# A change to a kernel

A Trainium2 kernel in raw Bass. Each change is traced through the code before it is run; then its result is given, and at the end why.

## The inputs

From the reference program:

~~~python
D_MODEL = 1024
BATCH = 1
SEQ = 512
DEPTH = 2
GRID_W = 64
CTX_LEN = 256
N_MIXERS = 3
DN_ALPHA = (2 * DEPTH) ** 0.25
DN_BETA = (8 * DEPTH) ** -0.25
LN_EPS = 1e-5
RK_HEAD = 64
RK_HEADS = D_MODEL // RK_HEAD
RK_DECAY_LORA = 64
RK_ICLR_LORA = 64
RK_GATE_LORA = 128
RK_DECAY_SCALE = math.exp(-0.5)
RK_GN_EPS = 64e-5
POOL_WINDOWS = (2, 4, 8, 16)
POOL_GROUP = D_MODEL // len(POOL_WINDOWS)
GDN_HEAD = 128
GDN_HEADS = D_MODEL // GDN_HEAD
GDN_CONV = 4
GDN_CHUNK = 64
GDN_NORM_EPS = 1e-6
GDN_IN = 4 * D_MODEL + 4 * GDN_HEADS
D_FF = 2816
N_EXPERTS = 8
TOP_K = 2
D_FF_EXPERT = 1408
N_RWKV_LAYERS = len(range(0, DEPTH, N_MIXERS))
N_POOL_LAYERS = len(range(1, DEPTH, N_MIXERS))
N_GDN_LAYERS = len(range(2, DEPTH, N_MIXERS))
N_DENSE_LAYERS = len(range(0, DEPTH, 2))
N_MOE_LAYERS = len(range(1, DEPTH, 2))
DEPTH_2 = 1
HEAD_DIM = 64
MIX_WIDTH = D_MODEL
WIDTH_A = MIX_WIDTH // 2
WIDTH_B = MIX_WIDTH - WIDTH_A
N_HEADS_A = WIDTH_A // HEAD_DIM
CONV_WIDTH = 3
def setup_inputs(seed=0):
    out = dict(first_inputs(seed))
    for name, value in second_inputs(seed + 1).items():
        if name != "x":
            out[name + "_2"] = value
    return out
def setup_inputs(seed=0):
    import zlib
    import numpy as np
    out = dict(_drawn_inputs(seed))
    spreads = {}
    factors = {'ctx': 5.675,
     'c_ctx': 5.844,
     'rk_w1': 3.408,
     'rk_w2': 3.507,
     'rk_k_k': 6.218,
     'rk_lnx_g': 3.09,
     'rk_lnx_b': 8.0,
     'moe_router_b': 5.662,
     'norm1_g_2': 3.198,
     'q_norm_a_2': 8.0,
     'k_norm_a_2': 8.0,
     'q_norm_b_2': 8.0,
     'k_norm_b_2': 8.0,
     'lambda_q1_2': 3.799,
     'lambda_k1_2': 3.555,
     'lambda_q2_2': 4.277,
     'lambda_k2_2': 3.64,
     'conv_b_2': 5.056}
    for name, (base, spread) in spreads.items():
        noise = np.random.default_rng([zlib.crc32(name.encode()), seed]).standard_normal(out[name].shape)
        drawn = base * np.exp(spread * noise) if base else spread * noise
        out[name] = jnp.asarray(drawn.astype(out[name].dtype))
    for name, factor in factors.items():
        out[name] = (out[name] * factor).astype(out[name].dtype)
    return out
~~~

## The kernel

This version passes the check below. Parts that the changes do not touch are left out, as marked.

~~~python
from contextlib import ExitStack
import numpy as np
from concourse import mybir
from concourse.bass import AP, IndirectOffsetOnAxis, ds
F32 = mybir.dt.float32
I32 = mybir.dt.int32
F32R = mybir.dt.float32r
ALU = mybir.AluOpType
ACT = mybir.ActivationFunctionType
AX = mybir.AxisListType.X
P = 128
D = 1024
KT = D // P
SEQ = 512
CTX = 256
TOK = CTX + SEQ
HALF = TOK // 2
BANK = 512
FF = 2816
FT = FF // P
NE = 8
FE = 1408
ET = FE // P
TT = SEQ // P
ITEMS = 2 * SEQ // P + NE - 1
HCOL, YCOL = 176, 256
ALPHA = float((2 * 2) ** 0.25)
# ... lines 28 to 36 left out
SLOTS = 3
# ... lines 38 to 41 left out
COLS = {}
# ... lines 43 to 49 left out
CONST = {}
# ... lines 51 to 57 left out
class Marks:
    def __init__(self, sem, names, first=0):
        self.sem, self.names, self.next, self.first = sem, list(names), 0, first
        assert len(set(self.names)) == len(self.names)
    def at(self, name, it=0):
# ... lines 63 to 71 left out
class Ring:
    def __init__(self, nc, ctx):
        self.all = ctx.enter_context(nc.sbuf_tensor("w_ring", [P, SLOTS * SLOT], F32))
        self.buf = [self.all[:, s * SLOT:(s + 1) * SLOT] for s in range(SLOTS)]
        self.loaded = [ctx.enter_context(nc.semaphore(f"w_loaded{s}")) for s in range(SLOTS)]
        self.used = [ctx.enter_context(nc.semaphore(f"w_used{s}")) for s in range(SLOTS)]
        self.drained = [ctx.enter_context(nc.semaphore(f"ps_drained{s}")) for s in range(SLOTS)]
        self.rounded = [ctx.enter_context(nc.semaphore(f"w_rounded{s}")) for s in range(SLOTS)]
        self.split = [ctx.enter_context(nc.semaphore(f"w_split{s}")) for s in range(SLOTS)]
        self.splits = [0] * SLOTS
        self.fills = [0] * SLOTS
        self.drains = [0] * SLOTS
    def used_at(self, s, k):
        return self.fills[s] + k + 2
    def drained_at(self, s, k):
        return self.drains[s] + k + 2
    def end(self, n, drains_per_chunk=1):
        for s in range(SLOTS):
            k = n // SLOTS + (s < n % SLOTS)
            self.fills[s] += k
            self.drains[s] += k * drains_per_chunk
class Split:
    def __init__(self, nc, ctx, ring, name, width):
        self.nc, self.ring, self.width = nc, ring, width
        hi, lo = (ctx.enter_context(nc.sbuf_tensor(f"sb_{q}_{name}", [P, SLOTS, width], F32R)) for q in ("hi", "lo"))
        self.hi, self.lo = ([t[:, s, :] for s in range(SLOTS)] for t in (hi, lo))
    def leading(self, act, s, trip):
        act.wait_ge(self.ring.loaded[s], (self.ring.fills[s] + trip + 1) * 16)
        self.nc.scalar.activation(self.hi[s], self.ring.buf[s][:, 0:self.width], ACT.Copy).then_inc(
            self.ring.rounded[s], 1)
    def rest(self, dve, s, trip):
        dve.wait_ge(self.ring.rounded[s], self.ring.splits[s] + trip + 1)
        w = self.ring.buf[s][:, 0:self.width]
        self.nc.vector.tensor_tensor(self.lo[s], w, self.hi[s].bitcast(F32), ALU.subtract).then_inc(self.ring.split[s], 1)
    def project(self, pe, ps, n, m_tiles, k_tiles, hi, lo):
        ring = self.ring
        def body(s, trip, c):
            pe.wait_ge(ring.split[s], ring.splits[s] + trip + 1)
            pe.wait_ge(ring.drained[s], ring.drained_at(s, trip - 1))
            for m in range(m_tiles):
                out = ps[:, 2 * s + m, :]
                for k in range(k_tiles):
                    at = (k * m_tiles + m) * P
                    w_hi = self.hi[s][:, at:at + P]
                    w_lo = self.lo[s][:, at:at + P]
                    pe.matmul(out, w_hi, lo(k), start=(k == 0), stop=False)
                    pe.matmul(out, w_lo, hi(k), start=False, stop=False)
                    last = pe.matmul(out, w_hi, hi(k), start=False, stop=(k == k_tiles - 1))
            last.then_inc(ring.used[s], 1)
        over_chunks(pe, n, body)
    def end(self, n):
# ... lines 123 to 128 stand in the diff
def over_chunks(eng, n, body):
    trips = n // SLOTS
    if trips:
        with eng.Fori(0, trips) as i:
            for s in range(SLOTS):
                body(s, i, i * SLOTS + s)
    for s in range(n % SLOTS):
        body(s, trips, trips * SLOTS + s)
def load_chunks(sp, ring, src, n, width):
    def body(s, trip, c):
        sp.wait_ge(ring.used[s], ring.used_at(s, trip - 1))
        sp.dma_start(ring.buf[s][:, 0:width], src[ds(c, 1), :, :].rearrange("a p n -> (a p) n")).then_inc(
            ring.loaded[s], 16)
    over_chunks(sp, n, body)
def project(pe, ring, ps, n, m_tiles, k_tiles, moving, width=BANK, between=None):
    def body(s, trip, c):
        pe.wait_ge(ring.loaded[s], (ring.fills[s] + trip + 1) * 16)
        pe.wait_ge(ring.drained[s], ring.drained_at(s, trip - 1))
        for m in range(m_tiles):
            for k in range(k_tiles):
                at = (k * m_tiles + m) * P
                last = pe.matmul(ps[:, 2 * s + m, 0:width], ring.buf[s][:, at:at + P], moving(k),
                                 start=(k == 0), stop=(k == k_tiles - 1))
        last.then_inc(ring.used[s], 1)
    over_chunks(pe, n, body)
class Kernel:
    def __init__(self, nc, A):
        self.nc, self.A = nc, A
        self.ctx = ExitStack()
        self.held = []
    def sb(self, ctx, name, *shape):
# ... lines 160 to 165 stand in the diff
        sem = self.nc.alloc_semaphore(name=name)
        self.held.append(sem)
        return sem
    def give_back(self):
        self.nc.clear_and_free_semaphores(self.held)
        self.nc.all_engine_barrier()
        self.held = []
    def col(self, name, i=0, n=1):
        a = COLS[name][0] + i
        return self.par[:, a:a + n]
# ... lines 176 to 178 left out
    def build(self):
        nc = self.nc
        with self.ctx:
            ctx = self.ctx
# ... lines 183 to 185 left out
            self.mod = self.sb(ctx, "mod", 3, 48, 2)
            self.tiny = self.sb(ctx, "tiny", 8)
            self.cs = self.sb(ctx, "c_silu", 3, KT, 2)
            self.ps = ctx.enter_context(nc.psum_tensor("ps", [P, 8, BANK], F32))
# ... lines 190 to 193 left out
            self.s_hi, self.s_lo, self.parted = self.sem("parts_leading"), self.sem("parts_rest"), 0
# ... lines 195 to 220 left out
    def opening(self, h, xx, xk, xv, xr, TW, TA, TG, s_wr):
        nc, A, ring, ps, mod = self.nc, self.A, self.ring, self.ps, self.mod
        S, V, G = nc.scalar, nc.vector, nc.gpsimd
# ... lines 224 to 238 left out
        with ExitStack() as st:
# ... lines 240 to 243 left out
            AW = [h[:, :, :].rearrange("p k n -> p (k n)")[:, i * 2048:(i + 1) * 2048] for i in range(3)]
# ... lines 245 to 462 left out
        nc, A, ring, ps = self.nc, self.A, self.ring, self.ps
        V, S, G = nc.vector, nc.scalar, nc.gpsimd
# ... lines 465 to 670 left out
                            pool.wait_ge(f_pe.sem, f_pe.at("norm", p))
# ... lines 672 to 934 left out
                                act.wait_ge(f_pool.sem, f_pool.at("A", p - 1))
# ... lines 936 to 1104 left out
    def residual(self, name, src, n, m_tiles, k_tiles, moving, layer, gate, alpha, load_x=None, parts=False):
        with ExitStack() as st:
            split = None
            if parts:
                split = Split(self.nc, st, self.ring, name, m_tiles * k_tiles * P)
                split.whole = [moving(k) for k in range(k_tiles)]
                split.x_hi, split.x_lo = (st.enter_context(self.nc.sbuf_tensor(f"sb_{name}_{q}", [P, k_tiles, SEQ], F32R))
# ... lines 1112 to 1119 left out
        nc, ring, ps, X = self.nc, self.ring, self.ps, self.X
        T = X if alpha is None else self.T
        V = nc.vector
        width = m_tiles * k_tiles * P
# ... lines 1124 to 1127 left out
            def _(sp):
                if load_x is not None:
                    sp.dma_start(X[:, :, :], load_x).then_inc(s_x, 16)
                load_chunks(sp, ring, src, n, width)
            @block.tensor
            def _(pe):
                if split:
                    pe.wait_ge(self.s_lo, self.parted + k_tiles)
                    split.project(pe, ps, n, m_tiles, k_tiles, lambda k: split.x_hi[:, k, :], lambda k: split.x_lo[:, k, :])
                else:
                    project(pe, ring, ps, n, m_tiles, k_tiles, moving)
# ... lines 1139 to 1175 left out
        H = self.H
# ... lines 1177 to 1183 left out
    def norm(self, name, src, gamma, beta, layer, scale, shift, center=True):
        nc, ps, X, H, mod = self.nc, self.ps, self.X, self.H, self.mod
        V, S = nc.vector, nc.scalar
# ... lines 1187 to 1192 left out
        with ExitStack() as st:
            SQ, R = self.sb(st, name + "sq", KT, SEQ), self.sb(st, name + "r", SEQ)
            gs = self.sb(st, name + "gs", KT)
            with nc.Block() as block:
# ... lines 1197 to 1207 left out
                def _(act):
# ... lines 1209 to 1215 left out
                    if center:
                        for k in tiles:
                            act.wait_ge(dve_m.sem, dve_m.at(f"n{k}"))
                            S.activation(X[:, k, :], src[:, k, :], ACT.Identity, bias=beta[:, k:k + 1],
                                         scale=gamma[:, k:k + 1]).then_inc(*act_m.did(f"x{k}"))
                @block.vector
                def _(dve):
                    if center:
                        dve.wait_ge(pe_m.sem, pe_m.at("mean"))
                        for k in tiles:
                            V.tensor_tensor(src[:, k, :], src[:, k, :], ps[:, 6, :], ALU.subtract).then_inc(
                                *dve_m.did(f"c{k}"))
                    else:
                        V.tensor_tensor(gs[:, :], gamma, mod[:, layer, scale:scale + KT, 0], ALU.mult).then_inc(
# ... lines 1230 to 1236 left out
                    for k in tiles:
# ... lines 1238 to 1241 left out
                        V.tensor_scalar(H[:, k, :], X[:, k, :] if center else H[:, k, :],
                                        mod[:, layer, scale + k, 0:1] if center else gs[:, k:k + 1],
                                        mod[:, layer, shift + k, 0:1], ALU.mult, ALU.add).then_inc(*dve_m.did(f"h{k}"))
    def rwkv_out(self):
        self.residual("wo", self.A["w_o"], 4, 2, KT, lambda k: self.B0[:, k, :], 0, 16, ALPHA, load_x=self.A["xT"], parts=True)
        self.norm("ln00", self.T, self.col("lng", 0, 8), self.col("lnb", 0, 8), 0, 32, 24)
    def ffn(self):
        nc, A, ring, ps, H, X, mod = self.nc, self.A, self.ring, self.ps, self.H, self.X, self.mod
        S, V = nc.scalar, nc.vector
        silu_m = [self.sem(f"ffn_silu{s}") for s in range(SLOTS)]
        s_zero = self.sem("rows_zeroed")
        s_aw = [self.sem(f"ada_later_in{i}") for i in range(2)]
        s_ada, s_asum, s_mod, s_scaled = (self.sem(f"ffn_{q}") for q in ("ada_scaled", "ada_summed", "ada_added", "x_scaled"))
        NB, UP = 24, 16
# ... lines 1256 to 1262 stand in the diff
                    if j:
                        sp.wait_ge(s_ada, KT * (j - 1) + 4 * half + 4)
                    sp.dma_start(AW[half], A["w_ada"][NB + 2 * j + half]).then_inc(s_aw[half], 16)
            def ada_scale(dve, j):
                if j >= 2:
                    dve.wait_ge(s_asum, j - 1)
                for kt in range(KT):
                    if kt % 4 == 0:
                        dve.wait_ge(s_aw[kt // 4], 16 * (j + 1))
                    w, scale = AW[kt // 4][:, kt % 4 * BANK:kt % 4 * BANK + BANK], self.cs[:, 1 + j // 12, kt, 0:1]
                    if kt == 0:
                        V.tensor_scalar(ACC[:, j % 2, :], w, scale, None, ALU.mult).then_inc(s_ada, 1)
                    else:
                        dve.wait_ge(s_ada, KT * j + kt)
                        V.scalar_tensor_tensor(out=ACC[:, j % 2, :], in0=w, scalar=scale, in1=ACC[:, j % 2, :], op0=ALU.mult,
                                               op1=ALU.add).then_inc(s_ada, 1)
            def ada_sum(pe, j):
# ... lines 1280 to 1282 left out
                for n in range(4):
                    last = pe.matmul(ps[:, 6 + j % 2, 2 * n:2 * n + 2], ACC[:, j % 2, n * P:(n + 1) * P], self.con("ones", 0, 2),
                                     start=True, stop=True)
                last.then_inc(s_asum, 1)
            def ada_add(dve, j):
                layer, at = 1 + j // 12, 4 * (j % 12)
# ... lines 1289 to 1307 stand in the diff
                        pool.dma_start(self.A["x_rows"][ds(i * P, P), :], self.A["zeros"][:, 0:D]).then_inc(s_zero, 16)
                    with pool.Fori(NE, ITEMS) as i:
                        pool.dma_start(self.A["y_rows"][ds(i * P, P), :], self.A["zeros"][:, 0:D]).then_inc(s_zero, 16)
                    pool.wait_ge(s_zero, 16 * (ITEMS + 2 + ITEMS - NE))
# ... lines 1312 to 1395 stand in the diff
        R, WIDE = SEQ // GRID_W, GRID_W + 2 * PADW
        s_w, s_pe, s_a, s_g = (self.sem(f"pool_{q}") for q in ("w", "done", "scaled", "gate"))
        dve_m = self.marks("pool_dve", ["zero", "pad", "s2", "s4", "s8", "s16", "mean0", "mean1", "mean2", "mean3", "pooled", "gps"])
        Q = self.B0
        with ExitStack() as st:
            pads = [self.sb(st, f"pad{i}", KT, R, WIDE) for i in range(2)]
            gps = self.sb(st, "gps", KT)
            with nc.Block() as block:
                @block.sync
                def _(sp):
                    sp.dma_start(ring.buf[0][:, 0:2048], self.A["w_pool"]).then_inc(s_w, 16)
                @block.scalar
                def _(act):
                    nc.scalar.activation(T[:, :, :], X[:, :, :], ACT.Copy, scale=ALPHA).then_inc(s_a, 1)
# ... lines 1410 to 1421 left out
                def _(dve):
# ... lines 1423 to 1433 left out
                    for i, (lo, back, ahead) in enumerate(((1, 1, 0), (2, 1, 1), (4, 2, 2), (8, 4, 4))):
                        a, b = pads[i % 2], pads[(i + 1) % 2]
                        hi = WIDE - ahead - (0, 1, 2, 4)[i]
# ... lines 1437 to 1474 left out
        nc, A, ps, H = self.nc, self.A, self.ps, self.H
        V, S = nc.vector, nc.scalar
# ... lines 1477 to 1493 left out
            before, steps = self.sb(st, "before", P), self.sb(st, "steps", 4 + ITEMS)
# ... lines 1495 to 1499 left out
                def _(sp):
                    sp.dma_start(rw[:, :], A["w_router"]).then_inc(s_w, 16)
                    sp.dma_start(rb[:, :], A["router_b"].broadcast_to([P, NE])).then_inc(s_w, 16)
                    sp.dma_start(low[:, :], A["tie_mask"].broadcast_to([P, NE * NE])).then_inc(s_w, 16)
                    sp.dma_start(before[:, :], A["before"]).then_inc(s_w, 16)
                    sp.dma_start(steps[:, :], A["steps"].broadcast_to([P, 4 + ITEMS])).then_inc(s_w, 16)
# ... lines 1506 to 1603 left out
                    V.tensor_tensor(end[:, :], start[:, :], nt[:, :], ALU.add).then_inc(*dve_m.did("end"))
# ... lines 1605 to 1639 left out
    def experts(self):
        nc, A, ring, ps = self.nc, self.A, self.ring, self.ps
        V, S = nc.vector, nc.scalar
        UP, DOWN = FE // HCOL, D // YCOL
# ... lines 1644 to 1648 left out
        RAW = 2 * SLOTS
        loaded = [self.sem(f"moe_w_loaded{r}") for r in range(RAW)]
# ... lines 1651 to 1663 left out
        with ExitStack() as st:
            def parted(name, *shape):
                return (st.enter_context(nc.sbuf_tensor(f"sb_{name}_{q}", [P, *shape], F32R)) for q in ("hi", "lo"))
            XI = self.sb(st, "x_in", D)
            G, HR = self.sb(st, "esilu", 2, HCOL), self.sb(st, "hid_rows", FE)
# ... lines 1669 to 1760 left out
                    def leading(c, i):
                        s, at = slot_at(c, i)
                        r, n = raw_at(c, i)
                        act.wait_ge(loaded[r], (n + 1) * 16)
                        S.activation(WH[:, s, :], raw[r], ACT.Copy).then_inc(rounded[s], 1)
# ... lines 1766 to 1805 left out
                    def rest(c, i, between=None):
                        s, at = slot_at(c, i)
                        dve.wait_ge(rounded[s], at + 1)
                        if between is not None:
                            rest_of(c, i, slice(0, SLOT // 2))
                            between()
                        rest_of(c, i, slice(SLOT // 2 if between is not None else 0, SLOT)).then_inc(parts[s], 1)
# ... lines 1813 to 1862 left out
        nc, A, ps, T, X = self.nc, self.A, self.ps, self.T, self.X
        V, S = nc.vector, nc.scalar
# ... lines 1865 to 1870 left out
            def _(pool):
                for t in range(TT):
                    for c, buf in enumerate((YA, YB)):
                        nc.gpsimd.indirect_dma_start(
                            self.token_rows(buf, t), None, A["y_rows"],
                            IndirectOffsetOnAxis(ap=self.row_at[:, t, c:c + 1], axis=0)).then_inc(s_in[t], 16)
            @block.scalar
            def _(act):
                S.activation(T[:, :, :], X[:, :, :], ACT.Copy, scale=ALPHA).then_inc(s_t, 1)
            @block.tensor
            def _(pe):
                for t in range(TT):
                    pe.wait_ge(dve_m.sem, dve_m.at(f"b{t}"))
                    for m in range(KT):
                        last = pe.transpose(ps[:, m, t * P:(t + 1) * P], YA[:, 2 * t + m // 4, (m % 4) * P:(m % 4 + 1) * P],
                                            self.con("id"))
                        if t == TT - 1:
                            last.then_inc(s_pe, 1)
# ... lines 1889 to 1903 left out
        nc, A, ring, ps, X, T, H, mod = self.nc, self.A, self.ring, self.ps, self.X, self.T, self.H, self.mod
        V, S = nc.vector, nc.scalar
# ... lines 1906 to 1919 left out
            def _(act):
                self.nc.scalar.activation(self.X[:, :, :], self.T[:, :, :], ACT.Copy).then_inc(s, 1)
    def qkv(self, QK, VV, lam):
        nc, A, ring, ps, H = self.nc, self.A, self.ring, self.ps, self.H
        V, S = nc.vector, nc.scalar
# ... lines 1925 to 1935 left out
                def _(sp):
                    sp.dma_start(tab[0:33, :], A["bias_table"]).then_inc(s_b[0], 16)
                    sp.dma_start(oh[0:33, :], A["bucket_onehot"]).then_inc(s_b[0], 16)
                    load_chunks(sp, ring, A["w_qk"], 8, 2 * KT * P)
                    sp.wait_ge(s_b[2], 2)
                    sp.dma_start(A["bias_rows"], row[0:12, :]).then_inc(s_b[3], 16)
                    sp.wait_ge(s_b[3], 16)
# ... lines 1943 to 1960 left out
                    def body(s, trip, c):
                        act.wait_ge(ring.used[s], ring.used_at(s, trip))
                        S.activation(QK[:, ds(2 * c, 2), :], ps[:, 2 * s:2 * s + 2, :], ACT.Copy).then_inc(ring.drained[s], 1)
# ... lines 1964 to 1976 left out
                def _(sp):
                    load_chunks(sp, ring, A["w_v"], NV, 4 * BANK)
                    sp.dma_start(sums[:, :, :], A["head_sums"]).then_inc(s_sel, 16)
                    sp.dma_start(spread[0:32, :, :], A["head_spread"]).then_inc(s_sel, 16)
# ... lines 1981 to 2029 left out
    def heads(self, QK, VV, lam, O):
        nc, ps = self.nc, self.ps
        V, S, G = nc.vector, nc.scalar, nc.gpsimd
        GW = SEQ + (TT - 1) * P
        units = [(t, kind, q) for t in range(TT) for kind in (1, 0) for q in range(TT)]
        U, HUGE = len(units), 3.0e38
        LAG_TURN, LAG_PV, LAG_SUM = 2, 3, 5
# ... lines 2037 to 2039 left out
        steps = range(U + LAG_SUM + 4)
# ... lines 2041 to 2060 left out
        with ExitStack() as st:
# ... lines 2062 to 2073 left out
            with nc.Block() as block:
                @block.sync
                def _(sp):
                    for t in range(TT):
                        if t >= 2:
                            sp.wait_ge(dve_m.sem, dve_m.at(f"b{last_of(t - 2, 0)}.1"))
                        for i, head in ((2, t + 8), (0, 2 * t), (1, 2 * t + 1)):
                            sp.dma_start(GT2[t % 2][:, i, :], self.toeplitz(head, GW)).then_inc(s_g[t % 2], 16)
# ... lines 2082 to 2155 left out
                def _(act):
                    for n in steps:
                        (t, kind, q), (t2, kind2, q2), (t3, kind3, q3) = due(n, 0), due(n, LAG_TURN), due(n, LAG_PV)
                        if t is not None:
                            if n >= 3:
                                act.wait_ge(pe_m.sem, pe_m.at(f"t{n - 3}"))
                            for h in range(2):
                                act.wait_ge(dve_m.sem, dve_m.at(f"b{n}.{h}"))
                                S.activation(PR[:, 2 * (n % 3) + h, :], SC[:, 2 * (n % 2) + h, :], ACT.Exp, bias=low[:, n, h:h + 1],
                                             scale=-1.0, accum_out=sums[:, n, h:h + 1]).then_inc(*act_m.did(f"e{n}.{h}"))
# ... lines 2166 to 2180 left out
                        if (kind5, q5) == (1, 3):
                            act.wait_ge(pe_m.sem, pe_m.at(f"sub{t5}"))
                            S.activation(R[:, :], ps[:, OUTB, :], ACT.Sqrt, bias=self.tiny[:, 2:3], scale=1.0 / P).then_inc(
                                *act_m.did(f"root{t5}"))
                @block.vector
                def _(dve):
# ... lines 2187 to 2196 left out
                    for n in steps:
# ... lines 2198 to 2227 left out
                        if (kind7, q7) == (1, 3):
# ... lines 2229 to 2231 left out
                            dve.wait_ge(dve_m.sem, dve_m.at(f"obn{t7}"))
                            V.tensor_scalar(O[:, t7 + 4, :], ON[:, 0, :], self.col("sub"), 1.0 - LAMBDA_INIT, ALU.mult,
                                            ALU.mult).then_inc(*dve_m.did(f"obg{t7}"))
    def toeplitz(self, head, width):
        a = self.A["bias_rows"]
# ... lines 2237 to 2243 stand in the diff
        cv = [self.sem(f"conv{s}") for s in range(SLOTS)]
        hid = [self.sem(f"conv_hid{s}") for s in range(SLOTS)]
# ... lines 2246 to 2274 stand in the diff
                        pool.sem_inc(q, 1)
# ... lines 2276 to 2302 stand in the diff
                        for n, tap in enumerate((0, 2)):
                            dve.wait_ge(cv[s], trip * 6 + 2 * n + 3)
                            for m in range(2):
# ... lines 2306 to 2323 stand in the diff
        m // width, P, (k // P) * width)
def _cols(v):
    return np.asarray(v).reshape(-1, P).T
def _constants():
    c = np.zeros((P, NCONST), np.float32)
    def put(name, a):
        lo, hi = CONST[name]
        c[:, lo:hi] = a.reshape(P, hi - lo)
# ... lines 2332 to 2354 left out
def _layout(z):
    g = {k: np.asarray(v) for k, v in z.items()}
    par = np.zeros((P, NCOL), np.float32)
    def put(name, a):
        lo, hi = COLS[name]
# ... lines 2360 to 2389 left out
    def side(x, y):
# ... lines 2391 to 2404 left out
    up = np.stack([g["moe_w1"][0], g["moe_w3"][0]], 2).reshape(NE, KT, P, 2, FE // HCOL, HCOL)
# ... lines 2406 to 2420 left out
    up = g["w_up_2"][0]
# ... lines 2422 to 2446 left out
    A = {n: nc.dram_tensor(n, a.shape, mybir.dt.from_np(a.dtype), kind="ExternalInput").ap()
         for n, a in arrays.items()}
# ... lines 2449 to 2454 left out
~~~

## The check

Each version is built for the chip and then run in the instruction-level simulator with its race detector on. The run must end, and the outputs must be finite and agree with the reference within bounds. A version can fail by a data race, a semaphore race, a deadlock, NaN or inf, wrong values, a read of memory that it has not written, or a refusal by the build. The simulator fills memory that was never written with NaN and refuses most reads of bytes that still belong to an earlier tile.

## Change 1, to the kernel above

~~~diff
--- before.py
+++ after.py
@@ -123,6 +123,72 @@
         for s in range(SLOTS):
             self.ring.splits[s] += n // SLOTS + (s < n % SLOTS)
         self.ring.end(n)
+class Stream:
+    UP, DOWN, EARLY, HALF = FT, KT, 9, FT // 2
+    def __init__(self, kernel, ctx, name):
+        self.nc, self.ring, self.name = kernel.nc, kernel.ring, name
+        self.hi, self.lo = ([ctx.enter_context(self.nc.sbuf_tensor(f"sb_{q}_{name}{i}", [P, 2 * KT * P], F32R)) for i in range(2)]
+                            for q in ("hi", "lo"))
+        self.w_hi, self.w_lo, self.half, self.x_hi, self.x_lo = (
+            kernel.sem(f"{name}_{q}") for q in ("weights_leading", "weights_rest", "half_used", "hidden_leading", "hidden_rest"))
+    def where(self, item):
+        if item < self.UP:
+            return item, 0, 2 * KT * P
+        return self.UP + (item - self.UP) // 2, (item - self.UP) % 2 * self.HALF * P, self.HALF * P
+    def chunk_used(self, eng, n):
+        eng.wait_ge(self.ring.used[n % SLOTS], self.ring.used_at(n % SLOTS, n // SLOTS))
+    def leading(self, act, item):
+        n, at, width = self.where(item)
+        before = item - 2
+        if 0 <= before:
+            if before >= self.UP and (before - self.UP) % 2 == 0:
+                act.wait_ge(self.half, (before - self.UP) // 2 + 1)
+            else:
+                self.chunk_used(act, self.where(before)[0])
+        act.wait_ge(self.ring.loaded[n % SLOTS], (self.ring.fills[n % SLOTS] + n // SLOTS + 1) * 16)
+        self.nc.scalar.activation(self.hi[item % 2][:, 0:width], self.ring.buf[n % SLOTS][:, at:at + width], ACT.Copy).then_inc(
+            self.w_hi, 1)
+    def rest(self, dve, item):
+        n, at, width = self.where(item)
+        dve.wait_ge(self.w_hi, item + 1)
+        self.nc.vector.tensor_tensor(self.lo[item % 2][:, 0:width], self.ring.buf[n % SLOTS][:, at:at + width],
+                                     self.hi[item % 2][:, 0:width].bitcast(F32), ALU.subtract).then_inc(self.w_lo, 1)
+    def up(self, pe, ps, n, hi, lo):
+        ring, s, w_hi, w_lo = self.ring, n % SLOTS, self.hi[n % 2], self.lo[n % 2]
+        pe.wait_ge(self.w_lo, n + 1)
+        pe.wait_ge(ring.drained[s], ring.drained_at(s, n // SLOTS - 1))
+        for m in range(2):
+            out = ps[:, 2 * s + m, :]
+            for k in range(KT):
+                at = (2 * k + m) * P
+                pe.matmul(out, w_hi[:, at:at + P], lo(k), start=(k == 0), stop=False)
+                pe.matmul(out, w_lo[:, at:at + P], hi(k), start=False, stop=False)
+                last = pe.matmul(out, w_hi[:, at:at + P], hi(k), start=False, stop=(k == KT - 1))
+        last.then_inc(ring.used[s], 1)
+    def down(self, pe, ps, c, hi, lo):
+        ring, n = self.ring, self.UP + c
+        s = n % SLOTS
+        out = ps[:, 2 * s, :]
+        pe.wait_ge(ring.drained[s], ring.drained_at(s, n // SLOTS - 1))
+        for b in range(2):
+            item = self.UP + 2 * c + b
+            w_hi, w_lo = self.hi[item % 2], self.lo[item % 2]
+            pe.wait_ge(self.w_lo, item + 1)
+            for i in range(self.HALF):
+                k, at = b * self.HALF + i, i * P
+                if c == 0:
+                    pe.wait_ge(self.x_lo, k + 1)
+                pe.matmul(out, w_hi[:, at:at + P], lo(k), start=(k == 0), stop=False)
+                pe.matmul(out, w_lo[:, at:at + P], hi(k), start=False, stop=False)
+                last = pe.matmul(out, w_hi[:, at:at + P], hi(k), start=False, stop=(k == FT - 1))
+            last.then_inc(*((ring.used[s], 1) if b else (self.half, 1)))
+    def hidden_leading(self, act, k, x, hi):
+        s = k % SLOTS
+        act.wait_ge(self.ring.drained[s], self.ring.drained_at(s, k // SLOTS))
+        self.nc.scalar.activation(hi, x, ACT.Copy).then_inc(self.x_hi, 1)
+    def hidden_rest(self, dve, k, x, lo, hi):
+        dve.wait_ge(self.x_hi, k + 1)
+        self.nc.vector.tensor_tensor(lo, x, hi.bitcast(F32), ALU.subtract).then_inc(self.x_lo, 1)
 def with_next(n, s, trip, c, f):
     if not isinstance(c, int) or c + 1 < n:
         f((s + 1) % SLOTS, trip + (s == SLOTS - 1))
@@ -160,6 +226,10 @@
         return ctx.enter_context(self.nc.sbuf_tensor("sb_" + name, [P, *shape], F32))
     def right(self, ctx, name):
         return ctx.enter_context(self.nc.sbuf_tensor("sb_" + name, [P, KT, SEQ], F32, side="right"))
+    def shared(self, ctx, name, *shape):
+        with self.nc.sbuf_tensor(f"sb_{name}", [P, *shape], F32) as whole:
+            pass
+        return whole, ctx.enter_context(self.nc.sbuf_tensor(f"sb_{name}_rest", [P, *shape], F32R))
     def marks(self, name, names, first=0):
         return Marks(self.sem(name), names, first)
     def sem(self, name):
@@ -1256,7 +1326,8 @@
         def steps(n):
             return [(c % SLOTS, c // SLOTS, c) for c in range(n)]
         with ExitStack() as st:
-            HID, G, ACC = self.sb(st, "hid", FT, SEQ), self.sb(st, "silu", SLOTS, SEQ), self.sb(st, "ada_acc", 2, BANK)
+            HID, REST = self.shared(st, "hid", FT, SEQ)
+            G, ACC = self.sb(st, "silu", SLOTS, SEQ), self.sb(st, "ada_acc", 2, BANK)
             AW = [H[:, 4 * i:4 * i + 4, :].rearrange("p k n -> p (k n)") for i in range(2)]
             def ada_load(sp, j):
                 for half in range(2):
@@ -1289,19 +1360,31 @@
                 dve.wait_ge(s_asum, j + 1)
                 V.tensor_tensor(mod[:, layer, at:at + 4, 0], ps[:, 6 + j % 2, 0:8].rearrange("p (a b) -> p a b", b=2)[:, :, 0],
                                 self.col("adab", 48 * layer + at, 4), ALU.add).then_inc(s_mod, 1)
-            up_split = ExitStack()
-            split = Split(nc, up_split, ring, "ffn_up", 2 * KT * P)
-            HH, HL = (up_split.enter_context(nc.sbuf_tensor(f"sb_ffn_{q}", [P, KT, SEQ], F32R)) for q in ("hh", "hl"))
+            flow = Stream(self, st, "ffn")
+            FEAT = st.enter_context(nc.sbuf_tensor("sb_ffn_features", [P, 2 * KT, SEQ], F32R))
+            EARLY = st.enter_context(nc.sbuf_tensor("sb_ffn_early", [P, flow.EARLY, SEQ], F32R))
+            HH, HL = FEAT[:, 0:KT, :], FEAT[:, KT:2 * KT, :]
+            def hidden_hi(k):
+                return EARLY[:, k, :] if k < flow.EARLY else FEAT[:, k - flow.EARLY, :]
+            def hidden_lo(k):
+                return REST[:, k, :]
+            def whole(k):
+                return HID[:, k, :]
             with nc.Block() as block:
                 @block.sync
                 def _(sp):
-                    for s, trip, c in steps(FT):
+                    for s, trip, c in steps(FT + KT):
                         sp.wait_ge(ring.used[s], ring.used_at(s, trip - 1))
-                        sp.dma_start(ring.buf[s][:, 0:2 * KT * P], A["w_ffn13"][c]).then_inc(ring.loaded[s], 16)
+                        if c < FT:
+                            sp.dma_start(ring.buf[s][:, 0:2 * KT * P], A["w_ffn13"][c]).then_inc(ring.loaded[s], 16)
+                        else:
+                            sp.dma_start(ring.buf[s][:, 0:FT * P], A["w_ffn2"][c - FT]).then_inc(ring.loaded[s], 16)
                         if c == 6:
                             sp.wait_ge(self.s_lo, self.parted + KT)
                         if 6 <= c < 6 + UP:
                             ada_load(sp, c - 6)
+                        if c >= FT:
+                            ada_load(sp, UP + c - FT)
                 @block.gpsimd
                 def _(pool):
                     with pool.Fori(0, ITEMS + 2) as i:
@@ -1312,84 +1395,74 @@
                 @block.tensor
                 def _(pe):
                     pe.wait_ge(self.s_lo, self.parted + KT)
-                    for s, trip, c in steps(FT):
-                        pe.wait_ge(ring.split[s], ring.splits[s] + trip + 1)
-                        pe.wait_ge(ring.drained[s], ring.drained_at(s, trip - 1))
-                        for m in range(2):
-                            out = ps[:, 2 * s + m, :]
-                            for k in range(KT):
-                                at = (2 * k + m) * P
-                                w_hi, w_lo = split.hi[s][:, at:at + P], split.lo[s][:, at:at + P]
-                                pe.matmul(out, w_hi, HL[:, k, :], start=(k == 0), stop=False)
-                                pe.matmul(out, w_lo, HH[:, k, :], start=False, stop=False)
-                                last = pe.matmul(out, w_hi, HH[:, k, :], start=False, stop=(k == KT - 1))
-                        last.then_inc(ring.used[s], 1)
+                    for c in range(FT):
+                        flow.up(pe, ps, c, lambda k: HH[:, k, :], lambda k: HL[:, k, :])
                         if 5 <= c < 5 + UP:
                             ada_sum(pe, c - 5)
-                @block.scalar
-                def _(act):
-                    self.split_features(act, None, HH, HL)
-                    split.leading(act, 0, 0)
-                    for s, trip, c in steps(FT):
-                        with_next(FT, s, trip, c, lambda s1, t1: split.leading(act, s1, t1))
-                        act.wait_ge(ring.used[s], ring.used_at(s, trip))
-                        act.wait_ge(ring.drained[s], ring.drained_at(s, trip - 1))
-                        S.activation(G[:, s, :], ps[:, 2 * s, :], ACT.Silu).then_inc(silu_m[s], 1)
-                @block.vector
-                def _(dve):
-                    self.split_features(None, dve, HH, HL)
-                    split.rest(dve, 0, 0)
-                    for s, trip, c in steps(FT):
-                        with_next(FT, s, trip, c, lambda s1, t1: split.rest(dve, s1, t1))
-                        if 4 <= c < 4 + UP:
-                            ada_scale(dve, c - 4)
-                        dve.wait_ge(silu_m[s], trip + 1)
-                        V.tensor_tensor(HID[:, c, :], G[:, s, :], ps[:, 2 * s + 1, :], ALU.mult).then_inc(ring.drained[s], 1)
-                        if 6 <= c < 6 + UP:
-                            ada_add(dve, c - 6)
-            up_split.close()
-            split.end(FT)
-            self.parted += KT
-            T = self.T = self.right(self.t, "t_again")
-            with nc.Block() as block:
-                @block.sync
-                def _(sp):
-                    for s, trip, c in steps(KT):
-                        sp.wait_ge(ring.used[s], ring.used_at(s, trip - 1))
-                        sp.dma_start(ring.buf[s][:, 0:FT * P], A["w_ffn2"][c]).then_inc(ring.loaded[s], 16)
-                        ada_load(sp, UP + c)
-                @block.tensor
-                def _(pe):
-                    for s, trip, c in steps(KT):
-                        pe.wait_ge(ring.loaded[s], (ring.fills[s] + trip + 1) * 16)
-                        pe.wait_ge(ring.drained[s], ring.drained_at(s, trip - 1))
-                        for k in range(FT):
-                            last = pe.matmul(ps[:, 2 * s, :], ring.buf[s][:, k * P:(k + 1) * P], HID[:, k, :],
-                                             start=(k == 0), stop=(k == FT - 1))
-                        last.then_inc(ring.used[s], 1)
+                    for c in range(KT):
+                        flow.down(pe, ps, c, hidden_hi, hidden_lo)
                         if c:
                             ada_sum(pe, UP + c - 1)
                     ada_sum(pe, NB - 1)
                 @block.scalar
                 def _(act):
-                    S.activation(T[:, :, :], X[:, :, :], ACT.Copy, scale=ALPHA).then_inc(s_scaled, 1)
+                    self.split_features(act, None, HH, HL)
+                    flow.leading(act, 0)
+                    for s, trip, c in steps(FT):
+                        flow.leading(act, c + 1)
+                        if 1 <= c <= flow.EARLY:
+                            flow.hidden_leading(act, c - 1, whole(c - 1), hidden_hi(c - 1))
+                        if c == 12:
+                            S.activation(X[:, :, :], X[:, :, :], ACT.Copy, scale=ALPHA).then_inc(s_scaled, 1)
+                        flow.chunk_used(act, c)
+                        act.wait_ge(ring.drained[s], ring.drained_at(s, trip - 1))
+                        S.activation(G[:, s, :], ps[:, 2 * s, :], ACT.Silu).then_inc(silu_m[s], 1)
+                    for k in range(flow.EARLY, FT):
+                        if k == flow.HALF:
+                            flow.leading(act, FT + 1)
+                        flow.hidden_leading(act, k, whole(k), hidden_hi(k))
+                    for item in range(FT + 2, FT + 2 * KT):
+                        flow.leading(act, item)
                 @block.vector
                 def _(dve):
+                    self.split_features(None, dve, HH, HL)
+                    flow.rest(dve, 0)
+                    for s, trip, c in steps(FT):
+                        flow.rest(dve, c + 1)
+                        if 4 <= c < 4 + UP:
+                            ada_scale(dve, c - 4)
+                        if 2 <= c < flow.EARLY + 2:
+                            flow.hidden_rest(dve, c - 2, whole(c - 2), hidden_lo(c - 2), hidden_hi(c - 2))
+                        dve.wait_ge(silu_m[s], trip + 1)
+                        V.tensor_tensor(whole(c), G[:, s, :], ps[:, 2 * s + 1, :], ALU.mult).then_inc(ring.drained[s], 1)
+                        if 6 <= c < 6 + UP:
+                            ada_add(dve, c - 6)
+                    for k in range(flow.EARLY, FT):
+                        if k == flow.HALF:
+                            flow.rest(dve, FT + 1)
+                        flow.hidden_rest(dve, k, whole(k), hidden_lo(k), hidden_hi(k))
                     dve.wait_ge(s_scaled, 1)
-                    for s, trip, c in steps(KT):
+                    for c in range(KT):
+                        s = (FT + c) % SLOTS
+                        if c + 1 < KT:
+                            flow.rest(dve, FT + 2 * c + 2)
                         ada_scale(dve, UP + c)
                         if c >= 2:
                             ada_add(dve, UP + c - 2)
-                        dve.wait_ge(ring.used[s], ring.used_at(s, trip))
-                        V.scalar_tensor_tensor(out=T[:, c, :], in0=ps[:, 2 * s, :], scalar=mod[:, 0, 40 + c, 0:1], in1=T[:, c, :],
+                        flow.chunk_used(dve, FT + c)
+                        V.scalar_tensor_tensor(out=X[:, c, :], in0=ps[:, 2 * s, :], scalar=mod[:, 0, 40 + c, 0:1], in1=X[:, c, :],
                                                op0=ALU.mult, op1=ALU.add).then_inc(ring.drained[s], 1)
+                        if c + 1 < KT:
+                            flow.rest(dve, FT + 2 * c + 3)
                     for j in (NB - 2, NB - 1):
                         ada_add(dve, j)
                     dve.wait_ge(s_mod, NB)
                     for j in (8, 32):
                         V.tensor_scalar(mod[:, 1:3, j:j + 8, 0], mod[:, 1:3, j:j + 8, 0], 1.0, None, ALU.add)
-            ring.end(KT)
-        self.norm("ln01", self.T, self.col("lng", 8, 8), self.col("lnb", 8, 8), 1, 8, 0)
+            ring.end(FT + KT)
+        self.parted += KT
+        self.T = self.right(self.t, "t_again")
+        self.norm("ln01", X, self.col("lng", 8, 8), self.col("lnb", 8, 8), 1, 8, 0)
     def pool(self):
         nc, ring, ps, X, T, H = self.nc, self.ring, self.ps, self.X, self.T, self.H
         V = nc.vector
@@ -2237,7 +2310,7 @@
         x = a[ds(head, 1), 0:1]
         return AP(x.tensor, x.offset, [(1, P), (1, width)])
     def convffn(self):
-        nc, A, ring, ps, X, T, H = self.nc, self.A, self.ring, self.ps, self.X, self.T, self.H
+        nc, A, ring, ps, X, H, mod = self.nc, self.A, self.ring, self.ps, self.X, self.H, self.mod
         V, S = nc.vector, nc.scalar
         self.norm("rms2", X, self.col("n2g", 0, 8), None, 2, 32, 24, center=False)
         W = 2 * KT * P + 8
@@ -2246,29 +2319,48 @@
         sl = [self.sem(f"conv_silu{s}") for s in range(SLOTS)]
         s_z = self.sem("conv_zero")
         with ExitStack() as st:
-            HH, HL = (st.enter_context(nc.sbuf_tensor(f"sb_conv_{q}", [P, KT, SEQ], F32R)) for q in ("hh", "hl"))
-            with nc.Block() as block:
-                @block.scalar
-                def _(act):
-                    self.split_features(act, None, HH, HL)
-                @block.vector
-                def _(dve):
-                    self.split_features(None, dve, HH, HL)
-            self.h.close()
-            HID = self.sb(st, "chid", FT, SEQ)
+            HID, REST = self.shared(st, "chid", FT, SEQ)
             UP = self.sb(st, "up", SLOTS, 2, SEQ + 2)
             CV, PC = self.sb(st, "cv", SLOTS, 2, SEQ), self.sb(st, "convw", FT, 8)
-            s_pc = self.sem("convw_in")
-            up_split = ExitStack()
-            split = Split(nc, up_split, ring, "conv_up", 2 * KT * P)
+            flow = Stream(self, st, "conv")
+            HH = st.enter_context(nc.sbuf_tensor("sb_conv_hh", [P, KT, SEQ], F32R))
+            EARLY = st.enter_context(nc.sbuf_tensor("sb_conv_early", [P, flow.EARLY, SEQ], F32R))
+            self.h.close()
+            HL = self.h.enter_context(nc.sbuf_tensor("sb_conv_hl", [P, KT, SEQ], F32R, side="right"))
+            s_pc, s_o = self.sem("convw_in"), [self.sem(f"stored{c}") for c in range(KT)]
+            s_out = self.sem("out_summed")
+            def hidden_hi(k):
+                if k < flow.EARLY:
+                    return EARLY[:, k, :]
+                k -= flow.EARLY
+                return HH[:, k, :] if k < KT else HL[:, k - KT, :]
+            def hidden_lo(k):
+                return REST[:, k, :]
+            def whole(k):
+                return HID[:, k, :]
             with nc.Block() as block:
                 @block.sync
                 def _(sp):
                     sp.dma_start(PC[:, :, :], A["conv_cols"]).then_inc(s_pc, 16)
-                    load_chunks(sp, ring, A["w_up"], FT, 2 * KT * P)
+                    for n in range(FT + KT):
+                        s, trip = n % SLOTS, n // SLOTS
+                        sp.wait_ge(ring.used[s], ring.used_at(s, trip - 1))
+                        if n < FT:
+                            sp.dma_start(ring.buf[s][:, 0:2 * KT * P], A["w_up"][n]).then_inc(ring.loaded[s], 16)
+                        else:
+                            sp.dma_start(ring.buf[s][:, 0:FT * P], A["w_down"][n - FT]).then_inc(ring.loaded[s], 16)
+                    for c in range(KT):
+                        sp.wait_ge(s_out, c + 1)
+                        sp.dma_start(A["out"][:, c, :], X[:, c, :]).then_inc(s_o[c], 16)
+                    for c in range(KT):
+                        sp.wait_ge(s_o[c], 16)
                 @block.tensor
                 def _(pe):
-                    split.project(pe, ps, FT, 2, KT, lambda k: HH[:, k, :], lambda k: HL[:, k, :])
+                    pe.wait_ge(self.s_lo, self.parted + KT)
+                    for c in range(FT):
+                        flow.up(pe, ps, c, lambda k: HH[:, k, :], lambda k: HL[:, k, :])
+                    for c in range(KT):
+                        flow.down(pe, ps, c, hidden_hi, hidden_lo)
                 @block.gpsimd
                 def _(pool):
                     for q in (*cv, *hid):
@@ -2276,27 +2368,42 @@
                     nc.gpsimd.memset(UP[:, :, :, :], 0.0).then_inc(s_z, 1)
                 @block.scalar
                 def _(act):
-                    split.leading(act, 0, 0)
+                    self.split_features(act, None, HH, HL)
+                    flow.leading(act, 0)
                     act.wait_ge(s_z, 1)
-                    def body(s, trip, c):
-                        with_next(FT, s, trip, c, lambda s1, t1: split.leading(act, s1, t1))
-                        act.wait_ge(ring.used[s], ring.used_at(s, trip))
+                    for c in range(FT):
+                        s, trip = c % SLOTS, c // SLOTS
+                        flow.leading(act, c + 1)
+                        flow.chunk_used(act, c)
                         act.wait_ge(cv[s], trip * 6 + 1)
                         S.activation(UP[:, s, :, 1:SEQ + 1], ps[:, 2 * s:2 * s + 2, :], ACT.Copy).then_inc(
                             ring.drained[s], 1)
                         act.wait_ge(cv[s], trip * 6 + 7)
                         S.activation(CV[:, s, 1, :], CV[:, s, 1, :], ACT.Silu).then_inc(sl[s], 1)
-                    over_chunks(act, FT, body)
+                        if 1 <= c <= flow.EARLY:
+                            act.wait_ge(hid[(c - 1) % SLOTS], (c - 1) // SLOTS + 2)
+                            S.activation(hidden_hi(c - 1), whole(c - 1), ACT.Copy).then_inc(flow.x_hi, 1)
+                    for k in range(flow.EARLY, FT):
+                        if k == flow.HALF:
+                            flow.leading(act, FT + 1)
+                        act.wait_ge(hid[k % SLOTS], k // SLOTS + 2)
+                        S.activation(hidden_hi(k), whole(k), ACT.Copy).then_inc(flow.x_hi, 1)
+                    for item in range(FT + 2, FT + 2 * KT):
+                        flow.leading(act, item)
                 @block.vector
                 def _(dve):
-                    split.rest(dve, 0, 0)
+                    self.split_features(None, dve, HH, HL)
+                    flow.rest(dve, 0)
                     dve.wait_ge(s_pc, 16)
-                    def body(s, trip, c):
-                        with_next(FT, s, trip, c, lambda s1, t1: split.rest(dve, s1, t1))
+                    for c in range(FT):
+                        s, trip = c % SLOTS, c // SLOTS
+                        flow.rest(dve, c + 1)
+                        if 2 <= c < flow.EARLY + 2:
+                            flow.hidden_rest(dve, c - 2, whole(c - 2), hidden_lo(c - 2), hidden_hi(c - 2))
                         dve.wait_ge(ring.drained[s], ring.drained_at(s, trip))
                         dve.wait_ge(hid[s], trip + 1)
                         def w(i):
-                            return PC[:, ds(c, 1), i:i + 1].rearrange("p a b -> p (a b)")
+                            return PC[:, c, i:i + 1]
                         for m in range(2):
                             V.tensor_scalar(CV[:, s, m, :], UP[:, s, m, 1:SEQ + 1], w(4 * m + 1), w(4 * m + 3), ALU.mult,
                                             ALU.add).then_inc(cv[s], 1)
@@ -2306,18 +2413,20 @@
                                 V.scalar_tensor_tensor(out=CV[:, s, m, :], in0=UP[:, s, m, tap:tap + SEQ], scalar=w(4 * m + tap),
                                                        in1=CV[:, s, m, :], op0=ALU.mult, op1=ALU.add).then_inc(cv[s], 1)
                         dve.wait_ge(sl[s], trip + 1)
-                        V.tensor_tensor(HID[:, ds(c, 1), :].rearrange("p a n -> p (a n)"), CV[:, s, 0, :], CV[:, s, 1, :],
-                                        ALU.mult).then_inc(hid[s], 1)
-                    over_chunks(dve, FT, body)
-            up_split.close()
-            split.end(FT)
-            self.residual("down", A["w_down"], KT, 1, FT, lambda k: HID[:, k, :], 2, 40, None)
-        s_o = self.sem("stored")
-        with nc.Block() as block:
-            @block.sync
-            def _(sp):
-                sp.dma_start(A["out"], X[:, :, :]).then_inc(s_o, 16)
-                sp.wait_ge(s_o, 16)
+                        V.tensor_tensor(whole(c), CV[:, s, 0, :], CV[:, s, 1, :], ALU.mult).then_inc(hid[s], 1)
+                    for k in range(flow.EARLY, FT):
+                        if k == flow.HALF:
+                            flow.rest(dve, FT + 1)
+                        flow.hidden_rest(dve, k, whole(k), hidden_lo(k), hidden_hi(k))
+                    for c in range(KT):
+                        s = (FT + c) % SLOTS
+                        if c + 1 < KT:
+                            flow.rest(dve, FT + 2 * c + 2)
+                        flow.chunk_used(dve, FT + c)
+                        V.scalar_tensor_tensor(out=X[:, c, :], in0=ps[:, 2 * s, :], scalar=mod[:, 2, 40 + c, 0:1], in1=X[:, c, :],
+                                               op0=ALU.mult, op1=ALU.add).then_inc(s_out, 1)
+                        if c + 1 < KT:
+                            flow.rest(dve, FT + 2 * c + 3)
 def _blocks(w, width, dtype=np.float32):
     k, m = w.shape
     return np.ascontiguousarray(w.reshape(k // P, P, m // width, width).transpose(2, 1, 0, 3)).reshape(
~~~

### Trace

1. The diff, hunk by hunk.
 - New `Stream`: two hi/lo pairs of 8192 bytes per partition; semaphores `w_hi, w_lo, half, x_hi, x_lo`; `up` uses banks 2s and 2s+1, `down` uses bank 2s; both wait on `ring.drained`.
 - New `shared`: an F32 tensor opened and closed, then an F32R tensor of the same size.
 - `ffn`: `HID`/`REST` shared; `FEAT`, `EARLY`; a 30-chunk load; up and down in one block; X replaces T as the accumulator; `ring.end(FT + KT)`; `T` allocated after.
 - `convffn`: the same flow; `HL` placed after `self.h.close()`; `HH` reused; the output stored per tile through `s_out` and `s_o`; the `residual` call removed.

2. Item indices. UP = 22, HALF = 11. Item 21 is chunk 21; item 22 gives (22, 0, 1408), item 23 (22, 1408, 1408), item 37 (29, 1408, 1408). A chunk of `w_ffn2` is 22*128 = 2816 columns, so both halves fit. Buffer reuse: item 22 waits for chunk 20 used, item 23 for chunk 21, item 24 for `half` ≥ 1, item 25 for chunk 22 used. Each is the last reader of that parity, so the weight buffers are protected.

3. Can the start of `down` hang in `ffn`? PE c=0, b=0 needs `w_lo` ≥ 23 and `x_lo` 1..11. ACT issues item 22 at c=21, then hidden 9 and 10, then item 23 at k=11, then hidden 11..21, then item 24. Item 24 waits for `half` ≥ 1, which PE posts after k=10. DVE follows the same order. No wait needs a later instruction on its own queue, so this start proceeds.

4. Later `ffn` trips. DVE c=0: `rest(24)`, `ada_scale(16)`, `chunk_used(22)`, accumulation with `.then_inc(ring.drained[s], 1)`, then `rest(25)`. PE after `down(1)` calls `ada_sum(16)`; the scaling for it came earlier on DVE. PE at n=25 (slot 1, trip 8) waits for `drained_at(1, 7)` = base + 9, with the base offset of one that `k = -1` implies. Slot 1 has 7 drains from chunks 1, 4, ..., 19 and the eighth from chunk 22, which DVE posts here. It closes. `ring.end(30)` adds ten fills and ten drains per slot, matching the increments.

5. Does `hidden_hi` overwrite live features? FEAT slices 0..12 receive k = 9..21. ACT reaches k=9 only after `chunk_used(act, 21)`, so every `up` matmul has completed. In `convffn`, `HH` and `HL` are reused after the same wait. No race there.

6. Does `REST` over `HID` lose data? `hidden_rest` reads `x` and writes `lo` at the same bytes, elementwise, after `x_hi` says ACT's read is done. Slice k is not read through `whole(k)` afterwards. PE waits for `x_lo` ≥ k+1 at c=0 and later c follows on its queue. The in-place reuse holds, given that `shared` reuses one address range.

7. X in `ffn`: ACT scales X in place at c=12 and DVE waits for `s_scaled` before accumulating. `norm("ln01", X, ...)` subtracts in place, then ACT reads `src[:, k, :]` and writes the same slice after `n{k}`. The printed lines order this. `pool` refills `T` from X before using it.

8. Space. The sum for `ffn` before was 45056+6144+4096+49152+32768 = 137216; now 45056+6144+4096+32768+32768+18432 = 139264, so growth is 2048 bytes. `convffn` before, up phase: 45056+12336+12288+704+32768+49152 = 152304 with H closed. Now it is 45056+12336+12288+704+32768+16384+18432 = 137968, plus 16384 for H or HL, 154352. Growth is 2048 again, and the standing total is in omitted lines.

9. `convffn` up phase. ACT at c posts `ring.drained[s]` with the copy into `UP`, waits for `cv` and runs Silu; at its end it waits for `hid[(c-1) % 3]` ≥ (c-1)//3 + 2, which DVE posted one iteration earlier. DVE at c waits for `x_hi` ≥ c-1, posted by ACT in iteration c-1. No cycle appears. `cv` reaches 7 per trip by six increments and the initial one from Pool.

10. `convffn` down phase: who increments `ring.drained`? `down` waits `pe.wait_ge(ring.drained[s], ring.drained_at(s, n // SLOTS - 1))`. The increments in this block are ACT's `.then_inc(ring.drained[s], 1)` for c = 0..21 only: slot 0 gets 8 (0, 3, ..., 21), slots 1 and 2 get 7 each. The DVE accumulation reads
 `V.scalar_tensor_tensor(out=X[:, c, :], in0=ps[:, 2 * s, :], ... op1=ALU.add).then_inc(s_out, 1)`
 and posts only `s_out`; the `ffn` counterpart posted `ring.drained[s]`.

11. Numbers, with drains base d and a starting value d+1:
 - n=22, s=1, trip 7: needs `drained_at(1, 6)` = d+8; slot 1 holds d+1+7 = d+8. Passes.
 - n=23, s=2: needs d+8, holds d+8. Passes.
 - n=24, s=0, trip 8: needs `drained_at(0, 7)` = d+9, holds d+9. Passes.
 - n=25, s=1, trip 8: needs d+9, holds d+8.
 Could another engine supply the missing one? SP posts `s_pc`, `loaded` and `s_o`, Pool posts `cv`, `hid` and `s_z`, and ACT's remaining instructions post `s_hi`, `w_hi`, `sl` and `x_hi`. None posts `drained[1]`. Could the starting value be larger? The DVE up loop uses `drained_at(s, trip)` as the signal that copy `trip` is done, so a surplus would break that meaning; the exact count is what the code relies on.

12. The consequence. PE stops before `down` c=3. DVE finishes c=0..2 and stops in `chunk_used(25)`; ACT stops on a `half` or used wait for that chunk; SP posts three output tiles and waits for `s_out` ≥ 4. Every queue is blocked and nothing can advance `drained[1]`.

13. Weighing. Steps 2 to 9 leave no printed fault before this point. The missing drain count is met on every schedule at the fourth down chunk of `convffn`, so the forecast is a run that never ends, with PE waiting on `ps_drained1`.

Verdict before the run: it deadlocks (chance of passing: 4 in 100).

### Result

The version deadlocked.

~~~text
DeadlockException: Deadlock detected!
simulate(): machine quiescent with 17 timeline(s) still parked — deadlock:
  core 0 I-26716: parked on SemWait { wait: SyncWait { sync_type: semaphore, id: 104, ant_name: Some("w_used1"), wait_mode: sem_ge_imm, wait_value: Some(26), wait_reg: None }, receive_overhead_ns: 0 }
  core 0 I-28076: parked on SemWait { wait: SyncWait { sync_type: semaphore, id: 107, ant_name: Some("ps_drained1"), wait_mode: sem_ge_imm, wait_value: Some(24), wait_reg: None }, receive_overhead_ns: 12 }
  core 0 I-28683: parked on SemWait { wait: SyncWait { sync_type: semaphore, id: 213, ant_name: Some("conv_half_used"), wait_mode: sem_ge_imm, wait_value: Some(4), wait_reg: None }, receive_overhead_ns: 4 }
  core 0 I-29100: parked on SemWait { wait: SyncWait { sync_type: semaphore, id: 211, ant_name: Some("conv_weights_leading"), wait_mode: sem_ge_imm, wait_value: Some(31), wait_reg: None }, receive_overhead_ns: 7 }
[cut]
~~~

## Trying a fix

Steps 10 and 11 found this: `ps_drained1` at 24 is `down`'s wait for n=25, whose missing count is chunk 22's drain. `conv_half_used` at 4 is ACT's item 30, `conv_weights_leading` at 31 DVE's `rest(30)`, `w_used1` at 26 likely SP's load 28. The message is cut.

~~~diff
--- before.py
+++ after.py
@@ -2329,5 +2329,4 @@
             HL = self.h.enter_context(nc.sbuf_tensor("sb_conv_hl", [P, KT, SEQ], F32R, side="right"))
             s_pc, s_o = self.sem("convw_in"), [self.sem(f"stored{c}") for c in range(KT)]
-            s_out = self.sem("out_summed")
             def hidden_hi(k):
                 if k < flow.EARLY:
@@ -2351,5 +2350,6 @@
                             sp.dma_start(ring.buf[s][:, 0:FT * P], A["w_down"][n - FT]).then_inc(ring.loaded[s], 16)
                     for c in range(KT):
-                        sp.wait_ge(s_out, c + 1)
+                        s, trip = (FT + c) % SLOTS, (FT + c) // SLOTS
+                        sp.wait_ge(ring.drained[s], ring.drained_at(s, trip))
                         sp.dma_start(A["out"][:, c, :], X[:, c, :]).then_inc(s_o[c], 16)
                     for c in range(KT):
@@ -2425,5 +2425,5 @@
                         flow.chunk_used(dve, FT + c)
                         V.scalar_tensor_tensor(out=X[:, c, :], in0=ps[:, 2 * s, :], scalar=mod[:, 2, 40 + c, 0:1], in1=X[:, c, :],
-                                               op0=ALU.mult, op1=ALU.add).then_inc(s_out, 1)
+                                               op0=ALU.mult, op1=ALU.add).then_inc(ring.drained[s], 1)
                         if c + 1 < KT:
                             flow.rest(dve, FT + 2 * c + 3)
~~~

Each down accumulation now posts its slot's drain, so `down` for n=25 finds base + 9, as in `ffn`. The stores wait on the same increment: chunk n brings its slot to `drained_at(s, n // SLOTS)`. A slot's later drain follows the earlier one through PE's wait, so the shared count should not race. No space is added. What remains is a fault in values or in the reuse of `H`'s bytes by `HL` that the deadlock hid; that seems less likely than a pass. Chance of passing: 86 in 100.

The patched version passed the check.

The pass confirms that the drain count was the only fault this check sees, and that the stores may share it; the patched version was not run on a chip. The patch cures the fault: a bank is reused only after its reader has completed. It adds no order beyond that and keeps the per-tile stores. `convffn` still lacks the `ring.end(FT + KT)` that `ffn` has, which would matter to a later user of the ring. No hunk was tested alone.

## Why change 1 failed

A wait before a bank is reused needs an increment that comes only after the bank's last read has completed, in every phase that goes round the banks. Here the instruction that reads the bank last can post it. The rule comes from the code's own counts. Before the change the down phase ran through `residual`, whose accumulation likely posted the drain (its lines are left out). A chip would hang too (not run), since no engine can supply the increment.

The trace in hindsight. Steps 10 and 11 decided it and hold. The run also bears out the starting value of d+1 that step 11 inferred: chunk 22 passed its wait for 23 and chunk 25 did not get 24, so the semaphore stood at 23.

Step 12 has two false places. "stops in `chunk_used(25)`" is wrong for DVE: in c=3 `flow.rest(dve, FT + 2 * c + 2)` comes first. "SP posts three output tiles" is wrong: the stores follow all loads, and SP stops before loading chunk 28, so it stores none and never reaches the wait for `s_out` ≥ 4.

Step 6 assumed that `shared` reuses one address range, step 7 leaned partly on left-out norm lines, and step 8 lacked the standing total. The patched version keeps those lines and passes in the simulator.

To carry over. When a change gives a consumer's completion a new semaphore, check that the producer's bank-reuse wait still receives its increment, and count per slot to the first trip whose need exceeds what earlier phases left.
